# A change to a kernel

A Trainium2 kernel in raw Bass. Each change is traced through the code before it is run; then its result is given, and at the end why.

## The inputs

From the reference program:

~~~python
D_MODEL = 1024
BATCH = 1
SEQ = 512
DEPTH = 1
EPS = 1e-6
SGU_CHUNK = 128
SGU_GROUPS = 8
SGU_WIDTH = D_MODEL
SGU_GROUP_DIM = SGU_WIDTH // SGU_GROUPS
GLA_HEADS = 4
GLA_DK = D_MODEL // 2
GLA_DV = D_MODEL
GLA_HEAD_DK = GLA_DK // GLA_HEADS
GLA_HEAD_DV = GLA_DV // GLA_HEADS
GLA_LOWRANK = 16
GLA_GATE_NORMALIZER = 16.0
GLA_CHUNK = 64
D_FF = -(-(8 * D_MODEL) // (3 * 256)) * 256
IN_SIZES = (SGU_WIDTH, SGU_WIDTH, GLA_DK, GLA_DK, GLA_DV, GLA_DV, GLA_LOWRANK, D_MODEL, D_MODEL)
IN_COLS = 2 * SGU_WIDTH + 2 * GLA_DK + 2 * GLA_DV + GLA_LOWRANK + 2 * D_MODEL
kernel_name = "hybrid_gmlp_gla_gated_merge"
_drawn_inputs = setup_inputs
def setup_inputs(seed: int = 0) -> dict:
    key = jax.random.key(seed)
    ks = jax.random.split(key, 24)
    L = DEPTH
    nrm = jax.random.normal
    def dense(k, fan_in, fan_out):
        return nrm(k, (L, fan_in, fan_out), jnp.float32) * fan_in ** -0.5
    def gain(k, d):
        return 1.0 + 0.05 * nrm(k, (L, d), jnp.float32)
    return {
        "x": nrm(ks[0], (BATCH, SEQ, D_MODEL), jnp.float32),
        "norm1_w": gain(ks[1], D_MODEL),
        "w_in": dense(ks[2], D_MODEL, IN_COLS),
        "b_in": 0.02 * nrm(ks[3], (L, IN_COLS), jnp.float32),
        "sgu_ln_w": gain(ks[4], SGU_WIDTH),
        "sgu_ln_b": 0.02 * nrm(ks[5], (L, SGU_WIDTH), jnp.float32),
        "sgu_w": 0.5 * SGU_CHUNK ** -0.5 * nrm(ks[6], (L, SGU_GROUPS, SGU_CHUNK, SGU_CHUNK), jnp.float32),
        "sgu_b": 1.0 + 0.1 * nrm(ks[7], (L, SGU_GROUPS, SGU_CHUNK), jnp.float32),
        "w_gk2": dense(ks[8], GLA_LOWRANK, GLA_DK),
        "b_gk": 0.1 * nrm(ks[9], (L, GLA_DK), jnp.float32),
        "gla_norm_w": gain(ks[10], GLA_HEAD_DV),
        "w_branch_a": dense(ks[11], SGU_WIDTH, D_MODEL),
        "w_branch_b": dense(ks[12], GLA_DV, D_MODEL),
        "w_out": dense(ks[13], D_MODEL, D_MODEL),
        "norm2_w": gain(ks[14], D_MODEL),
        "w_ffn_gate": dense(ks[15], D_MODEL, D_FF),
        "w_ffn_up": dense(ks[16], D_MODEL, D_FF),
        "w_ffn_down": dense(ks[17], D_FF, D_MODEL),
        "final_norm_w": 1.0 + 0.05 * nrm(ks[18], (D_MODEL,), jnp.float32),
    }
def setup_inputs(seed=0):
    import zlib
    import numpy as np
    out = dict(_drawn_inputs(seed))
    spreads = {}
    factors = {'b_in': 3.514,
     'sgu_ln_w': 8.0,
     'sgu_ln_b': 38.011,
     'b_gk': 4.032,
     'gla_norm_w': 3.379,
     'sgu_b': 2.785,
     'norm2_w': 2.834}
    for name, (base, spread) in spreads.items():
        noise = np.random.default_rng([zlib.crc32(name.encode()), seed]).standard_normal(out[name].shape)
        drawn = base * np.exp(spread * noise) if base else spread * noise
        out[name] = __import__('jax').numpy.asarray(drawn.astype(out[name].dtype))
    for name, factor in factors.items():
        out[name] = (out[name] * factor).astype(out[name].dtype)
    return out
~~~

## The kernel

This version passes the check below. Parts that the changes do not touch are left out, as marked.

~~~python
from contextlib import ExitStack
import numpy as np
import concourse.bass as bass
from concourse import mybir
ALU = mybir.AluOpType
ACT = mybir.ActivationFunctionType
F32 = mybir.dt.float32
F32R = mybir.dt.float32r
BF16 = mybir.dt.bfloat16
U8 = mybir.dt.uint8
P = 128
SEQ = 512
D = 1024
TT = SEQ // P
KD = D // P
HEADS = 4
DK = 128
DV = 256
CHUNK = 64
NCH = SEQ // CHUNK
GROUPS = 8
LOWRANK = 16
DFF = 2816
KF = DFF // P
EPS = 1e-6
GATE_NORM = 16.0
KV_BANKS = (2, 3, 6, 7)
BLK = 2048
HALF = 512
C_U, C_V, C_Q, C_K, C_VG, C_R, C_LR, C_GA, C_GB = 0, 1024, 2048, 2560, 3072, 4096, 5120, 5136, 6160
B_VG = 0
B_QK = 8
B_RU = 12
B_MERGE = 20
B_OUT = 36
B_FFN = 40
FFN_IT = DFF // 256
B_DOWN = B_FFN + 2 * FFN_IT
DOWN_BLKS = KF // 2
N_BLKS = B_DOWN + DOWN_BLKS
K_QK, K_LR, K_R, K_U, K_GA, K_GB, K_BGK, K_GN, K_N1, K_N2, K_END = 0, 8, 9, 17, 25, 33, 41, 45, 47, 55, 63
KB = 1024
BASE = 16512
def build(nc, x, wstream, w_lr, cols, vbias, lnw, lnb, sgub, sgu_wt, w_gk2, ident_d, causal_d, finalw, out):
    with ExitStack() as ctx:
        def sb(name, kb, shape, dtype=F32):
            return nc.alloc_sbuf_tensor_at(name, shape, dtype, offset=BASE + int(kb * KB))
        def sem(name):
            return ctx.enter_context(nc.semaphore(name))
        raw = [sb(f"raw{s}", 8 * s, [P, BLK]) for s in range(2)]
        w_hi = [sb(f"w_hi{s}", 16 + 8 * s, [P, BLK], F32R) for s in range(2)]
        w_lo = [sb(f"w_lo{s}", 32 + 8 * s, [P, BLK], F32R) for s in range(2)]
# ... lines 53 to 58 left out
        hn = sb("hn", 96, [P, 2, D])
# ... lines 60 to 66 left out
        mg_hi = sb("mg_hi", 112, [P, KD, SEQ], F32R)
        mg_lo = sb("mg_lo", 128, [P, KD, SEQ], F32R)
# ... lines 69 to 72 left out
        htmp = [sb(f"htmp{s}", 144 + 4 * s, [P, 2, 4, P]) for s in range(2)]
        xnat = sb("xnat", 160, [P, 2, D])
        xtmp = sb("xtmp", 168, [P, 2, 4, P])
# ... lines 76 to 86 left out
        sct = sb("sct", 178, [P, TT, P])
# ... lines 88 to 106 left out
        keep = sb("keep", 206, [P, SEQ], BF16)
        causal = sb("causal", 207, [P, P], U8)
        par = sb("par", 207.125, [P, K_END])
        small = sb("small", 207.375, [P, 24])
        ms, sd, rstd = small[:, 0:4], small[:, 4:8], small[:, 8:12]
        eps = small[:, 12:13]
        warm = small[:, 13:14]
        first_ms, second_sum = small[:, 16:20], small[:, 20:24]
        decay = small[:, 16:24]
        causal_f = sb("causal_f", 194.5, [P, P])
        bnst = sb("bnst", 194, [P, TT, 2, 6])
        bnag = sb("bnag", 194.25, [P, TT, 2])
        bank = [ctx.enter_context(nc.psum_tensor(f"bank{b}", [P, HALF], F32)) for b in range(8)]
        raw_landed = [sem(f"raw_landed{s}") for s in range(2)]
        hi_ready, lo_ready, block_used = sem("hi_ready"), sem("lo_ready"), sem("block_used")
        x_landed = [sem(f"x_landed{t}") for t in range(TT)]
        h_landed, fw_landed, lr_landed = sem("h_landed"), sem("fw_landed"), sem("lr_landed")
        par_landed, ident_landed, gk2_landed = sem("par_landed"), sem("ident_landed"), sem("gk2_landed")
        vbias_landed, ln_landed = sem("vbias_landed"), sem("ln_landed")
        sgub_landed, swt_landed, causal_landed = sem("sgub_landed"), sem("swt_landed"), sem("causal_landed")
        eps_set, keep_set, ones_set, sct_zeroed = sem("eps_set"), sem("keep_set"), sem("ones_set"), sem("sct_zeroed")
        causal_set = sem("causal_set")
        swt_masked = sem("swt_masked")
        sq_sum, sd_ready, rstd_ready, norm_ready = sem("sq_sum"), sem("sd_ready"), sem("rstd_ready"), sem("norm_ready")
        turned, turned_w, xt_hi_ready, xt_ready = sem("turned"), sem("turned_w"), sem("xt_hi_ready"), sem("xt_ready")
        lr_hi_ready, lr_lo_ready, lr_done, glr_ready = sem("lr_hi_ready"), sem("lr_lo_ready"), sem("lr_done"), sem("glr_ready")
        acc_done, acc_free = sem("acc_done"), sem("acc_free")
        tile_done, tile_free = sem("tile_done"), sem("tile_free")
# ... lines 135 to 141 left out
        scores_done, sct_ready, kv_done, state_ready = sem("scores_done"), sem("sct_ready"), sem("kv_done"), sem("state_ready")
# ... lines 143 to 154 left out
        def wk(t, s):
            return t[s][:, :].rearrange("p (k n) -> p k n", k=KD)
        def wn(t, s):
            return t[s][:, :].rearrange("p (k n) -> p k n", k=2)
        @block.sync
        def _(sp):
            sp.dma_start(xn_in[:, 0, :], x[0:P, :]).then_inc(x_landed[0], 16)
            sp.dma_start(ident[:, :], ident_d).then_inc(ident_landed, 16)
            sp.dma_start(par[:, :], cols).then_inc(par_landed, 16)
            sp.dma_start(raw[0][:, :], wstream[0]).then_inc(raw_landed[0], 16)
            for t in range(1, TT):
                sp.dma_start(xn_in[:, t, :], x[t * P:(t + 1) * P, :]).then_inc(x_landed[t], 16)
            sp.dma_start(raw[1][:, :], wstream[1]).then_inc(raw_landed[1], 16)
            sp.dma_start(vbias_bc[:, :, :].rearrange("p a n -> p (a n)"), vbias.partition_broadcast(P)).then_inc(vbias_landed, 16)
            sp.dma_start(lr_raw[:, :, :], w_lr).then_inc(lr_landed, 16)
            with sp.Fori(1, N_BLKS // 2) as i:
                for s in range(2):
                    sp.wait_ge(hi_ready, i * 2 + (s - 1))
                    sp.wait_ge(lo_ready, i * 2 + (s - 1))
                    sp.dma_start(raw[s][:, :], wstream[bass.ds(i * 2 + s, 1)].rearrange("a p n -> (a p) n")
                                 ).then_inc(raw_landed[s], 16)
            sp.wait_ge(hi_ready, N_BLKS - 2)
            sp.wait_ge(lo_ready, N_BLKS - 2)
            sp.dma_start(raw[0][:, :], wstream[N_BLKS - 1]).then_inc(raw_landed[0], 16)
            for t in range(TT - 1):
                sp.wait_ge(y_ready, 2 * t + 2)
                sp.dma_start(out[t * P:(t + 1) * P, :], h[:, t, :]).then_inc(y_stored, 16)
            for hf in range(2):
                sp.wait_ge(y_ready, 2 * TT - 1 + hf)
                hs = slice(hf * HALF, (hf + 1) * HALF)
                sp.dma_start(out[(TT - 1) * P:TT * P, hs], h[:, TT - 1, hs]).then_inc(y_stored, 16)
            sp.wait_ge(y_stored, 16 * (TT + 1))
        @block.gpsimd
        def _(pool):
            def low(b, s, landed):
                pool.wait_ge(raw_landed[s], landed)
                pool.wait_ge(hi_ready, b + 1)
                pool.tensor_tensor(w_lo[s][:, :], raw[s][:, :], w_hi[s][:, :], ALU.subtract).then_inc(lo_ready, 1)
            low(0, 0, 16)
            low(1, 1, 16)
            pool.wait_ge(swt_landed, 16)
            pool.affine_select(out=swt[:, :, :], in_=swt[:, :, :], compare_op=ALU.is_ge, fill=0.0, base=0,
                               pattern=[[0, GROUPS], [1, P]], channel_multiplier=-1).then_inc(swt_masked, 1)
            with pool.Fori(1, N_BLKS // 2) as i:
                for s in range(2):
                    low(i * 2 + s, s, i * 16 + 16)
            low(N_BLKS - 1, 0, 16 * (N_BLKS // 2 + 1))
        @block.scalar
        def _(a):
            a.wait_ge(eps_set, 1)
            a.activation(warm, eps, ACT.Sqrt)
            def high(b, s, landed):
                a.wait_ge(raw_landed[s], landed)
                a.activation(w_hi[s][:, :], raw[s][:, :], ACT.Copy).then_inc(hi_ready, 1)
            def high2(b, s, used, n):
                a.wait_ge(used, n)
                high(b, s, (b - s) * 8 + 16)
            def stats(src, t, junk, n0):
                a.activation(junk[:, :], src, ACT.Square, accum_out=ms[:, t:t + 1]).then_inc(sq_sum, 1)
                a.wait_ge(sq_sum, n0 + t + 1)
                a.activation(sd[:, t:t + 1], ms[:, t:t + 1], ACT.Sqrt, bias=eps, scale=1.0 / D).then_inc(sd_ready, 1)
            def split_turned(tmp, t, n0):
                for hf in range(2):
                    a.wait_ge(turned_w, n0 + 2 * t + hf + 1)
                    a.activation(xt_hi[:, 4 * hf:4 * hf + 4, t * P:(t + 1) * P], tmp[:, hf], ACT.Copy
                                 ).then_inc(xt_hi_ready, 1)
            for t in range(TT):
                a.wait_ge(x_landed[t], 16)
                stats(xn_in[:, t, :], t, sq_junk0, 0)
                if t == 0:
                    a.dma_start(gk2[:, :], w_gk2).then_inc(gk2_landed, 16)
                    a.dma_start(causal_f[:, :], causal_d).then_inc(causal_landed, 16)
                    a.dma_start(swt[:, :, :], sgu_wt).then_inc(swt_landed, 16)
                if t == 1:
                    high(0, 0, 16)
                if t >= 1:
                    split_turned(xtmp, t - 1, 0)
            high(1, 1, 16)
            split_turned(xtmp, TT - 1, 0)
            a.dma_start(lnw_bc[:, :], lnw.partition_broadcast(P)).then_inc(ln_landed, 16)
            a.dma_start(lnb_bc[:, :], lnb.partition_broadcast(P)).then_inc(ln_landed, 16)
            a.dma_start(sgub_bc[:, :, :].rearrange("p g t -> p (g t)"), sgub.partition_broadcast(P)).then_inc(sgub_landed, 16)
            a.wait_ge(lr_landed, 16)
            a.activation(lr_hi[:, :, :], lr_raw[:, :, :], ACT.Copy).then_inc(lr_hi_ready, 1)
            with a.Fori(0, 2) as i:
                for j in range(4):
                    if j < 3:
# ... lines 242 to 249 left out
            def queries_or_keys(i):
                for j in range(2):
                    for t in range(2):
                        n = 2 * j + t
                        a.wait_ge(tile_done, i * 4 + (n + 1))
                        a.activation(qk[:, i * 4 + n, :], bank[n][:, :], ACT.Identity,
                                     bias=par[:, i * 4 + (K_QK + n):i * 4 + (K_QK + n) + 1]).then_inc(tile_free, 1)
                    high2(i * 2 + (B_QK + 2 + j), j, tile_done, i * 4 + (2 * j + 2))
# ... lines 258 to 266 left out
            a.wait_ge(bnag_ready, TT)
            a.activation(sd[:, :].unsqueeze(2), bnag[:, :, 1:2], ACT.Sqrt, bias=eps).then_inc(vsd_ready, 1)
            queries_or_keys(1)
            with a.Fori(0, HEADS) as i:
                def silu_r(t):
                    a.wait_ge(tile_done, i * 4 + (8 + t + 1))
                    a.activation(yb[:, bass.ds(i * 2 + t, 1), :], bank[t][:, :].unsqueeze(1), ACT.Silu,
                                 bias=par[:, bass.ds(i * 2 + (K_R + t), 1)]).then_inc(tile_free, 1)
# ... lines 275 to 298 left out
                a.wait_ge(ms_done, i + 1)
                a.activation(rs[:, :], bank[2][:, :], ACT.Sqrt, bias=eps).then_inc(osd_ready, 1)
            a.wait_ge(ya_ready, KD)
            for q in range(2):
# ... lines 303 to 306 left out
            with a.Fori(0, KD // 2) as i:
# ... lines 308 to 315 left out
                for t in range(2):
                    a.wait_ge(msum_ready, i * 2 + (t + 1))
                    a.activation(mg_hi[:, bass.ds(i * 2 + t, 1), :], prod_a[:, t:t + 1, :], ACT.Copy
                                 ).then_inc(mg_hi_ready, 1)
            a.wait_ge(branch_done, 2 * KD)
            a.dma_start(h[:, :, :], x.rearrange("(t p) n -> p t n", p=P)).then_inc(h_landed, 16)
            a.dma_start(fw[:, :], finalw.partition_broadcast(P)).then_inc(fw_landed, 16)
            for j in range(3):
                high2(B_OUT + 2 + j, j % 2, block_used, 6 + j + 1)
            def stats_h(t):
                a.wait_ge(acc_free, 24 + 2 * t + 2)
                stats(h[:, t, :], t, sq_junk, TT)
            def normalise_h(t):
                a.wait_ge(rstd_ready, TT + t + 1)
                if t >= 2:
                    a.wait_ge(turned, 2 * (TT + t - 1))
                a.activation(hn[:, t % 2, :], h[:, t, :], ACT.Identity, scale=rstd[:, t:t + 1]).then_inc(norm_ready, 1)
            stats_h(0)
            normalise_h(0)
            stats_h(1)
            normalise_h(1)
            stats_h(2)
            split_turned(htmp[0], 0, 8)
            normalise_h(2)
            split_turned(htmp[1], 1, 8)
            high2(B_FFN + 1, 1, acc_done, 24)
            stats_h(3)
            normalise_h(3)
            split_turned(htmp[0], 2, 8)
            split_turned(htmp[1], 3, 8)
            def gates(i, first=False):
                for t in range(2):
                    a.wait_ge(gate_done, i * 2 + (t + 1))
                    if not first:
                        a.wait_ge(act_ready, i * 2 + (t - 1))
                    a.activation(sil[:, t, :], bank[t][:, :], ACT.Silu).then_inc(sil_ready, 1)
                high2(i * 2 + (B_FFN + 2), 0, gate_done, i * 2 + 2)
                high2(i * 2 + (B_FFN + 3), 1, up_done, i * 2 + 2)
            def act_high(m, s):
                a.activation(ah[s][:, :, :], act[:, bass.ds(m * 2, 2), :], ACT.Copy).then_inc(ah_ready, 1)
            gates(0, True)
            a.wait_ge(act_ready, 2)
            act_high(0, 0)
            with a.Fori(1, FFN_IT) as i:
                gates(i)
            act_high(1, 1)
            high2(B_DOWN + 2, 0, block_used, 9 + 1)
            a.wait_ge(act_ready, KF)
            act_high(2, 0)
            with a.Fori(0, 4) as i:
                for s in range(2):
                    high2(i * 2 + (B_DOWN + 3 + s), 1 - s, block_used, i * 2 + (9 + 2 + s))
                    act_high(i * 2 + (3 + s), 1 - s)
            for t in range(TT):
                a.wait_ge(acc_free, 32 + 2 * t + 1)
                a.activation(sq_junk2[:, 0:HALF], h[:, t, 0:HALF], ACT.Square, accum_out=ms[:, t:t + 1]).then_inc(sq_sum, 1)
                a.wait_ge(sq_sum, 2 * TT + 2 * t + 1)
                a.activation(first_ms[:, t:t + 1], ms[:, t:t + 1], ACT.Identity, bias=eps, scale=1.0 / D
                             ).then_inc(first_ms_ready, 1)
                a.wait_ge(acc_free, 32 + 2 * t + 2)
                a.activation(sq_junk2[:, HALF:D], h[:, t, HALF:D], ACT.Square, accum_out=second_sum[:, t:t + 1]).then_inc(sq_sum, 1)
                a.wait_ge(sq_sum, 2 * TT + 2 * t + 2)
                a.wait_ge(first_ms_ready, t + 1)
                a.activation(sd[:, t:t + 1], second_sum[:, t:t + 1], ACT.Sqrt, bias=first_ms[:, t:t + 1], scale=1.0 / D
                             ).then_inc(sd_ready, 1)
        @block.vector
        def _(v):
            v.memset(eps, EPS).then_inc(eps_set, 1)
            v.memset(keep[:, :], 1.0).then_inc(keep_set, 1)
            v.memset(ones_dv[:, :], 1.0 / DV).then_inc(ones_set, 1)
            v.memset(sct[:, :, :], 0.0).then_inc(sct_zeroed, 1)
            v.wait_ge(keep_set, 1)
            v.memset(keep[:, :].rearrange("p (c t) -> p c t", t=CHUNK)[:, :, 0:1], 0.0).then_inc(keep_set, 1)
            v.wait_ge(par_landed, 16)
            def normalise(dst, src, t, n0):
                v.wait_ge(sd_ready, n0 + t + 1)
                v.reciprocal(rstd[:, t:t + 1], sd[:, t:t + 1]).then_inc(rstd_ready, 1)
                v.wait_ge(rstd_ready, n0 + t + 1)
                if t >= 2:
                    v.wait_ge(turned, 2 * (n0 + t - 1))
                v.tensor_scalar(dst, src, rstd[:, t:t + 1], None, ALU.mult).then_inc(norm_ready, 1)
            def weigh_turned(tmp, t, n0, kw, depth):
                for hf in range(2):
                    n = n0 + 2 * t + hf
                    v.wait_ge(turned, n + 1)
                    if n - n0 >= depth:
                        v.wait_ge(xt_ready, n + 1 - depth)
                    w = par[:, kw + 4 * hf:kw + 4 * hf + 4].unsqueeze(2).broadcast_to([P, 4, P])
                    v.tensor_tensor(tmp[:, hf], bank[2 * t + hf][:, :].rearrange("p (k t) -> p k t", k=4), w, ALU.mult
                                    ).then_inc(turned_w, 1)
            def low_turned(tmp, t, n0):
                for hf in range(2):
                    n = n0 + 2 * t + hf
                    v.wait_ge(xt_hi_ready, n + 1)
                    v.tensor_tensor(xt_lo[:, 4 * hf:4 * hf + 4, t * P:(t + 1) * P], tmp[:, hf],
                                    xt_hi[:, 4 * hf:4 * hf + 4, t * P:(t + 1) * P], ALU.subtract).then_inc(xt_ready, 1)
            normalise(xnat[:, 0, :], xn_in[:, 0, :], 0, 0)
            for t in range(1, TT):
                normalise(xnat[:, t % 2, :], xn_in[:, t, :], t, 0)
                weigh_turned(xtmp, t - 1, 0, K_N1, 2)
                low_turned(xtmp, t - 1, 0)
            weigh_turned(xtmp, TT - 1, 0, K_N1, 2)
            low_turned(xtmp, TT - 1, 0)
            v.wait_ge(lr_hi_ready, 1)
            v.tensor_tensor(lr_lo[:, :, :], lr_raw[:, :, :], lr_hi[:, :, :], ALU.subtract).then_inc(lr_lo_ready, 1)
            v.wait_ge(causal_landed, 16)
            v.tensor_copy(causal[:, :], causal_f[:, :]).then_inc(causal_set, 1)
            v.wait_ge(vbias_landed, 16)
            with v.Fori(0, 2) as i:
                for t in range(TT):
                    for hf in range(2):
# ... lines 427 to 441 left out
            v.wait_ge(zmin_ready, HEADS)
            v.tensor_tensor(g[:, :, :], g[:, :, :], zabs[:, :, :], ALU.subtract).then_inc(g_ready, 1)
            v.wait_ge(vsd_ready, 1)
            v.reciprocal(rstd[:, :], sd[:, :]).then_inc(vrstd_ready, 1)
            v.wait_ge(vrstd_ready, 1)
            v.wait_ge(ln_landed, 32)
            for t in range(TT):
                v.tensor_scalar(vgs[:, 1, t, :], vgs[:, 1, t, :], bnag[:, t, 0:1], rstd[:, t:t + 1],
                                ALU.subtract, ALU.mult).then_inc(vnorm_ready, 1)
            for t in range(TT):
                v.wait_ge(vnorm_ready, t + 1)
# ... lines 453 to 459 left out
            v.wait_ge(sgub_landed, 16)
            v.wait_ge(causal_set, 1)
            with v.Fori(0, HEADS) as i:
                v.tensor_tensor_scan(cum[:, :, :].rearrange("p c t -> p (c t)"), keep[:, :],
# ... lines 464 to 466 left out
                v.tensor_tensor(rest[:, :, :], cum[:, :, CHUNK - 1:CHUNK].broadcast_to([P, NCH, CHUNK]), cum[:, :, :],
                                ALU.subtract).then_inc(rest_ready, 1)
                v.wait_ge(exp_ready, i * 3 + 1)
                v.wait_ge(tile_free, 4 + 8)
                v.tensor_copy(decay.unsqueeze(2), expb[:, :, CHUNK - 1:CHUNK]).then_inc(decayed, 1)
                v.wait_ge(decayed, i * 4 + 1)
                v.scalar_tensor_tensor(expb[:, :, :].rearrange("p c t -> p (c t)"),
                                       qk[:, bass.ds(i, 1), :].rearrange("p a t -> p (a t)"), DK ** -0.5,
                                       expb[:, :, :].rearrange("p c t -> p (c t)"), ALU.mult, ALU.mult).then_inc(decayed, 1)
                v.wait_ge(exp_ready, i * 3 + 2)
                kh = qk[:, bass.ds(i + HEADS, 1), :].rearrange("p a (c t) -> p (a c) t", t=CHUNK)
                v.tensor_tensor(rest[:, :, :], kh, rest[:, :, :], ALU.mult).then_inc(decayed, 1)
                v.wait_ge(exp_ready, i * 3 + 3)
                v.tensor_tensor(cum[:, :, :], kh, cum[:, :, :], ALU.mult).then_inc(decayed, 1)
                for n in range(NCH - 1):
                    if n % 2 == 0:
                        v.wait_ge(kv_done, i * 4 + (n // 2 + 1))
                    kv = bank[KV_BANKS[n % 4]][:, 0:DV]
                    if n == 0:
                        v.wait_ge(scores_done, i + 1)
                        v.tensor_copy(state[:, 0, :], kv).then_inc(state_ready, 1)
                    else:
                        v.wait_ge(state_ready, i * 7 + n)
                        v.scalar_tensor_tensor(state[:, n, :], state[:, n - 1, :], decay[:, n:n + 1], kv,
                                               ALU.mult, ALU.add).then_inc(state_ready, 1)
                    if n == 1:
                        v.copy_predicated(sct[:, :, :], causal[:, :].unsqueeze(1).broadcast_to([P, TT, P]),
                                          bank[5][:, :].rearrange("p (t s) -> p t s", t=TT)).then_inc(sct_ready, 1)
                def gate_mixed(q):
                    v.wait_ge(mixed_done, i * 2 + (q + 1))
                    m = bank[4 - q][:, :].rearrange("p (n t) -> p n t", n=TT)
                    v.tensor_tensor(m, m, sgub_bc[:, bass.ds(i * 2 + q, 1), :].broadcast_to([P, TT, P]), ALU.add
                                    ).then_inc(mixed_biased, 1)
                    v.wait_ge(mixed_biased, i * 2 + (q + 1))
                    v.wait_ge(tile_free, i * 4 + (4 + 8 + 3 + q))
                    yg = ya[:, bass.ds(i * 2 + q, 1), :].rearrange("p a t -> p (a t)")
                    v.tensor_tensor(yg, yg, bank[4 - q][:, :], ALU.mult).then_inc(ya_ready, 1)
                gate_mixed(0)
                v.wait_ge(sq_ready, i * 2 + 2)
                v.tensor_tensor(osq[:, :], osq[:, :], rs[:, :], ALU.add).then_inc(osq_ready, 1)
                gate_mixed(1)
                for q in range(2):
                    yh = yb[:, bass.ds(i * 2 + q, 1), :].rearrange("p a t -> p (a t)")
                    v.scalar_tensor_tensor(yh, bank[6 + q][:, :], par[:, K_GN + q:K_GN + q + 1], yh, ALU.mult, ALU.mult
                                           ).then_inc(yb_scaled, 1)
                v.wait_ge(osd_ready, i + 1)
                v.reciprocal(rs[:, :], rs[:, :]).then_inc(orstd_ready, 1)
# ... lines 514 to 524 left out
            v.wait_ge(y_hi_ready, 4)
            v.tensor_tensor(yb_lo[:, 4:8, :], yb[:, 4:8, :], yb_hi[:, 4:8, :], ALU.subtract).then_inc(branch_free, 1)
            with v.Fori(0, KD // 2) as i:
                v.wait_ge(tile_free, i * 4 + (4 + 24 + 4))
# ... lines 529 to 537 left out
                for q in range(2):
                    v.wait_ge(mg_hi_ready, i * 2 + (q + 1))
                    v.tensor_tensor(mg_lo[:, bass.ds(i * 2 + q, 1), :], prod_a[:, q:q + 1, :],
                                    mg_hi[:, bass.ds(i * 2 + q, 1), :], ALU.subtract).then_inc(branch_free, 1)
            def residual(t, n0):
                for hf in range(2):
                    v.wait_ge(acc_done, n0 + 2 * t + hf + 1)
                    hs = h[:, t, hf * HALF:(hf + 1) * HALF]
                    v.tensor_tensor(hs, bank[2 * t + hf][:, :], hs, ALU.add).then_inc(acc_free, 1)
            v.wait_ge(h_landed, 16)
            def rstd_h(t):
                v.wait_ge(sd_ready, TT + t + 1)
                v.reciprocal(rstd[:, t:t + 1], sd[:, t:t + 1]).then_inc(rstd_ready, 1)
            residual(0, 16)
            rstd_h(0)
            residual(1, 16)
            rstd_h(1)
            residual(2, 16)
            weigh_turned(htmp[0], 0, 8, K_N2, 4)
            rstd_h(2)
            weigh_turned(htmp[1], 1, 8, K_N2, 4)
            low_turned(htmp[0], 0, 8)
            low_turned(htmp[1], 1, 8)
            residual(3, 16)
            rstd_h(3)
            weigh_turned(htmp[0], 2, 8, K_N2, 4)
            low_turned(htmp[0], 2, 8)
            weigh_turned(htmp[1], 3, 8, K_N2, 4)
            low_turned(htmp[1], 3, 8)
            def gated(i):
                for t in range(2):
                    v.wait_ge(sil_ready, i * 2 + (t + 1))
                    v.wait_ge(up_done, i * 2 + (t + 1))
                    v.tensor_tensor(act[:, bass.ds(i * 2 + t, 1), :], bank[2 + t][:, :].unsqueeze(1),
                                    sil[:, t:t + 1, :], ALU.mult).then_inc(act_ready, 1)
            def act_low(m, s):
                v.wait_ge(ah_ready, m + 1)
                v.tensor_tensor(al[s][:, :, :], act[:, bass.ds(m * 2, 2), :], ah[s][:, :, :], ALU.subtract
                                ).then_inc(al_ready, 1)
            gated(0)
            act_low(0, 0)
            with v.Fori(1, FFN_IT) as i:
                gated(i)
            act_low(1, 1)
            act_low(2, 0)
            with v.Fori(0, 4) as i:
                for s in range(2):
                    act_low(i * 2 + (3 + s), 1 - s)
            v.wait_ge(fw_landed, 16)
            def finish(t):
                v.wait_ge(sd_ready, 2 * TT + t + 1)
                v.reciprocal(rstd[:, t:t + 1], sd[:, t:t + 1]).then_inc(rstd_ready, 1)
                v.wait_ge(rstd_ready, 2 * TT + t + 1)
                for hf in range(2):
                    hs = slice(hf * HALF, (hf + 1) * HALF)
                    v.scalar_tensor_tensor(h[:, t, hs], h[:, t, hs], rstd[:, t:t + 1], fw[:, hs], ALU.mult, ALU.mult
                                           ).then_inc(y_ready, 1)
            residual(0, 24)
            for t in range(1, TT):
                finish(t - 1)
                residual(t, 24)
            finish(TT - 1)
        @block.tensor
        def _(pe):
            def turn(src, dst0, t, n0):
                pe.wait_ge(norm_ready, n0 + t + 1)
                for hf in range(2):
                    for k in range(4):
                        c = (4 * hf + k) * P
                        last = pe.transpose(bank[dst0 + hf][:, k * P:(k + 1) * P], src[:, c:c + P], ident[:, :])
                    last.then_inc(turned, 1)
            def arrived(b):
                pe.wait_ge(hi_ready, b + 1)
                pe.wait_ge(lo_ready, b + 1)
            def tile_T(dst, wh, wl, t, rh, rl, ts=slice(0, SEQ)):
                cs = slice(t * P, (t + 1) * P)
                for k in range(KD):
                    pe.matmul(dst, wh[:, k, cs], rh[:, k, ts], start=(k == 0), stop=False)
                    pe.matmul(dst, wh[:, k, cs], rl[:, k, ts], start=False, stop=False)
                    last = pe.matmul(dst, wl[:, k, cs], rh[:, k, ts], start=False, stop=(k == KD - 1))
                return last
            def block_N(s, lh, ll, first, last, before=None, after=None, between=None):
                wh, wl = wn(w_hi, s), wn(w_lo, s)
                for t in range(TT):
                    if before is not None:
                        before(t)
                    for hf in range(2):
                        cs = slice(hf * HALF, (hf + 1) * HALF)
                        for k in range(2):
                            ts = slice(t * P, (t + 1) * P)
                            dst = bank[2 * t + hf][:, :]
                            pe.matmul(dst, lh[:, k, ts], wh[:, k, cs], start=(first and k == 0), stop=False)
                            pe.matmul(dst, lh[:, k, ts], wl[:, k, cs], start=False, stop=False)
                            mm = pe.matmul(dst, ll[:, k, ts], wh[:, k, cs], start=False, stop=(last and k == 1))
                        if last:
                            mm.then_inc(acc_done, 1)
                        if between is not None and hf == 0:
                            between(t)
                    if after is not None:
                        after(t)
                if not last:
                    mm.then_inc(block_used, 1)
# ... lines 640 to 644 left out
            def turned_x(t):
                pe.wait_ge(xt_ready, 2 * t + 2)
            def turn_x(t):
                if t + 2 < TT:
                    turn(xnat[:, t % 2, :], 2 * (t + 2), t + 2, 0)
# ... lines 650 to 653 left out
                def free(t):
                    if b == 4:
                        pe.wait_ge(acc_free, 8 + 2 * t + 2)
# ... lines 657 to 661 left out
            def queries_or_keys(i):
                for j in range(2):
                    arrived(i * 2 + (B_QK + j))
                    for t in range(2):
                        n = 2 * j + t
                        pe.wait_ge(tile_free, i * 4 + (n + 1))
                        tile_T(bank[n][:, :], wk(w_hi, j), wk(w_lo, j), t, xt_hi, xt_lo).then_inc(tile_done, 1)
            pe.wait_ge(acc_free, 8 + 16)
            pe.sem_inc(tile_free, 4)
# ... lines 671 to 679 left out
            with pe.Fori(0, HEADS) as i:
                def gate_tile(j, t):
                    n = 2 * j + t
                    pe.wait_ge(tile_free, i * 4 + (8 + n + 3))
                    tile_T(bank[t][:, :], wk(w_hi, j), wk(w_lo, j), t, xt_hi, xt_lo).then_inc(tile_done, 1)
                def mix(q):
                    w = swt[:, bass.ds(i * 2 + q, 1), :].rearrange("p a t -> p (a t)")
                    for n in range(TT):
                        mm = pe.matmul(bank[4 - q][:, n * P:(n + 1) * P], vns[:, n, q * P:(q + 1) * P], w,
                                       start=True, stop=True)
                    mm.then_inc(mixed_done, 1)
# ... lines 691 to 700 left out
                for t in range(TT):
                    mm = pe.matmul(bank[5][:, t * P:(t + 1) * P], cum[:, 2 * t:2 * t + 2, :].rearrange("p c t -> p (c t)"),
                                   expb[:, 2 * t:2 * t + 2, :].rearrange("p c t -> p (c t)"), start=True, stop=True)
                mm.then_inc(scores_done, 1)
                gate_tile(1, 1)
                pe.wait_ge(ken_ready, i + 1)
                pe.wait_ge(staged, i * 2 + 2)
                for n in range(NCH - 1):
                    if n in (4, 6):
                        pe.wait_ge(state_ready, i * 7 + (n - 2))
                    r0 = (n % 2) * CHUNK
                    mm = pe.matmul(bank[KV_BANKS[n % 4]][:, 0:DV],
                                   ken[r0:r0 + CHUNK, n // 2, :], vst[r0:r0 + CHUNK, n // 2, :], start=True, stop=True)
                    if n % 2 == 1 or n == NCH - 2:
                        mm.then_inc(kv_done, 1)
                mix(0)
                pe.wait_ge(sct_ready, i + 1)
                pe.wait_ge(state_ready, i * 7 + 7)
                for q in range(2):
                    qs = slice(q * P, (q + 1) * P)
                    for t in range(TT):
                        pe.matmul(bank[6 + q][:, t * P:(t + 1) * P], vst[:, t, qs], sct[:, t, :],
                                  start=(t == 0), stop=(t == 0), skip_group_check=True)
                        for n in (2 * t, 2 * t + 1):
                            if n > 0:
                                mm = pe.matmul(bank[6 + q][:, n * CHUNK:(n + 1) * CHUNK], state[:, n - 1, qs], expb[:, n, :],
                                               start=False, stop=True, skip_group_check=True)
                    mm.then_inc(o_done, 1)
                mix(1)
                pe.wait_ge(osq_ready, i + 1)
                pe.matmul(bank[2][:, :], ones_dv[:, :], osq[:, :], start=True, stop=True).then_inc(ms_done, 1)
            pe.wait_ge(tile_free, 4 + 24)
            with pe.Fori(0, KD // 2) as i:
                for j in range(2):
                    arrived(i * 4 + (B_MERGE + j))
                    for t in range(2):
# ... lines 737 to 740 left out
                        if n == 3:
                            pe.wait_ge(ya_ready, KD)
                        tile_T(bank[n][:, :], wk(w_hi, j), wk(w_lo, j), t, xt_hi, xt_lo).then_inc(tile_done, 1)
                pe.wait_ge(branch_free, i * 2 + 1)
                for j, (yh, yl) in enumerate(((ya_hi, ya_lo), (yb_hi, yb_lo))):
                    arrived(i * 4 + (B_MERGE + 2 + j))
                    for t in range(2):
                        tile_T(bank[4 + 2 * j + t][:, :], wk(w_hi, j), wk(w_lo, j), t, yh, yl).then_inc(branch_done, 1)
            pe.wait_ge(tile_free, 4 + 40)
            for j in range(4):
                arrived(B_OUT + j)
                pe.wait_ge(branch_free, 2 * j + 3)
                ks = slice(2 * j, 2 * j + 2)
                def products_read(t):
                    if j == 0 and t >= 2:
                        pe.wait_ge(prod_ready, 2 * KD - 2 + 2 * (t - 2))
                def turn_first(t):
                    if j == 3 and t == 2:
                        turn(hn[:, 0, :], 0, 0, TT)
                def turn_second(t):
                    if j == 3 and t == 3:
                        turn(hn[:, 1, :], 2, 1, TT)
                block_N(j % 2, mg_hi[:, ks, :], mg_lo[:, ks, :], j == 0, j == 3, products_read, turn_first, turn_second)
            s0, s1 = slice(0, SEQ // 2), slice(SEQ // 2, SEQ)
            arrived(B_FFN)
            pe.wait_ge(xt_ready, 8 + 4)
            for t in range(2):
                tile_T(bank[t][:, s0], wk(w_hi, 0), wk(w_lo, 0), t, xt_hi, xt_lo, s0)
                turn(hn[:, t, :], 4 + 2 * t, 2 + t, TT)
            arrived(B_FFN + 1)
            for t in range(2):
                tile_T(bank[2 + t][:, s0], wk(w_hi, 1), wk(w_lo, 1), t, xt_hi, xt_lo, s0)
            pe.wait_ge(xt_ready, 16)
            for t in range(2):
                tile_T(bank[t][:, s1], wk(w_hi, 0), wk(w_lo, 0), t, xt_hi, xt_lo, s1).then_inc(gate_done, 1)
            for t in range(2):
                tile_T(bank[2 + t][:, s1], wk(w_hi, 1), wk(w_lo, 1), t, xt_hi, xt_lo, s1).then_inc(up_done, 1)
            with pe.Fori(1, FFN_IT) as i:
                arrived(i * 2 + B_FFN)
                for t in range(2):
                    pe.wait_ge(sil_ready, i * 2 + (t - 1))
                    tile_T(bank[t][:, :], wk(w_hi, 0), wk(w_lo, 0), t, xt_hi, xt_lo).then_inc(gate_done, 1)
                arrived(i * 2 + (B_FFN + 1))
                for t in range(2):
                    pe.wait_ge(act_ready, i * 2 + (t - 1))
                    tile_T(bank[2 + t][:, :], wk(w_hi, 1), wk(w_lo, 1), t, xt_hi, xt_lo).then_inc(up_done, 1)
            def down(m, s, first=False, last=False):
                arrived(m + B_DOWN)
                pe.wait_ge(al_ready, m + 1)
                def free(t):
                    if first and t == 0:
                        pe.wait_ge(sil_ready, KF)
                    if first and t == 1:
                        pe.wait_ge(act_ready, KF)
                block_N(s, ah[s], al[s], first, last, free)
# ... lines 796 to 801 left out
def _t_block(w, c0):
    return w[:, c0:c0 + 256].reshape(KD, P, 256).transpose(1, 0, 2).reshape(P, BLK)
def _n_block(w, j, c0=0):
    return w[256 * j:256 * (j + 1), c0:c0 + D].reshape(2, P, D).transpose(1, 0, 2).reshape(P, BLK)
def _tiles(v):
    return v.reshape(-1, P).T
def kernel(x, norm1_w, w_in, b_in, sgu_ln_w, sgu_ln_b, sgu_w, sgu_b, w_gk2, b_gk, gla_norm_w,
# ... lines 809 to 831 left out
    causal = ((tok[:, None] <= tok[None, :]) & (tok[:, None] // CHUNK == tok[None, :] // CHUNK)).astype(np.float32)
# ... lines 833 to 848 left out
    aps = {k: nc.dram_tensor(k, a.shape, mybir.dt.from_np(a.dtype), kind="ExternalInput").ap() for k, a in arrays.items()}
    aps["out"] = nc.dram_tensor("out", (SEQ, D), F32, kind="ExternalOutput").ap()
# ... lines 851 to 854 left out
~~~

## The check

Each version is built for the chip and then run in the instruction-level simulator with its race detector on. The run must end, and the outputs must be finite and agree with the reference within bounds. A version can fail by a data race, a semaphore race, a deadlock, NaN or inf, wrong values, a read of memory that it has not written, or a refusal by the build. The simulator fills memory that was never written with NaN and refuses most reads of bytes that still belong to an earlier tile.

## Change 1, to the kernel above

~~~diff
--- before.py
+++ after.py
@@ -110,7 +110,8 @@
         small = sb("small", 207.375, [P, 24])
         ms, sd, rstd = small[:, 0:4], small[:, 4:8], small[:, 8:12]
         eps = small[:, 12:13]
-        warm = small[:, 13:14]
+        scores_seen = sb("scores_seen", 207.5, [P, 1])
+        warm = [small[:, 13 + n:14 + n] for n in range(3)]
         first_ms, second_sum = small[:, 16:20], small[:, 20:24]
         decay = small[:, 16:24]
         causal_f = sb("causal_f", 194.5, [P, P])
@@ -118,6 +119,7 @@
         bnag = sb("bnag", 194.25, [P, TT, 2])
         bank = [ctx.enter_context(nc.psum_tensor(f"bank{b}", [P, HALF], F32)) for b in range(8)]
         raw_landed = [sem(f"raw_landed{s}") for s in range(2)]
+        first_half_low, second_half_low = sem("first_half_low"), sem("second_half_low")
         hi_ready, lo_ready, block_used = sem("hi_ready"), sem("lo_ready"), sem("block_used")
         x_landed = [sem(f"x_landed{t}") for t in range(TT)]
         h_landed, fw_landed, lr_landed = sem("h_landed"), sem("fw_landed"), sem("lr_landed")
@@ -125,7 +127,7 @@
         vbias_landed, ln_landed = sem("vbias_landed"), sem("ln_landed")
         sgub_landed, swt_landed, causal_landed = sem("sgub_landed"), sem("swt_landed"), sem("causal_landed")
         eps_set, keep_set, ones_set, sct_zeroed = sem("eps_set"), sem("keep_set"), sem("ones_set"), sem("sct_zeroed")
-        causal_set = sem("causal_set")
+        causal_set, seen = sem("causal_set"), sem("seen")
         swt_masked = sem("swt_masked")
         sq_sum, sd_ready, rstd_ready, norm_ready = sem("sq_sum"), sem("sd_ready"), sem("rstd_ready"), sem("norm_ready")
         turned, turned_w, xt_hi_ready, xt_ready = sem("turned"), sem("turned_w"), sem("xt_hi_ready"), sem("xt_ready")
@@ -190,19 +192,32 @@
                 pool.wait_ge(raw_landed[s], landed)
                 pool.wait_ge(hi_ready, b + 1)
                 pool.tensor_tensor(w_lo[s][:, :], raw[s][:, :], w_hi[s][:, :], ALU.subtract).then_inc(lo_ready, 1)
-            low(0, 0, 16)
+            def low_shared(b, s, landed, n):
+                pool.wait_ge(raw_landed[s], landed)
+                pool.wait_ge(hi_ready, b + 1)
+                pool.tensor_tensor(w_lo[s][:, 0:D], raw[s][:, 0:D], w_hi[s][:, 0:D], ALU.subtract
+                                   ).then_inc(first_half_low, 1)
+                pool.wait_ge(first_half_low, n)
+                pool.wait_ge(second_half_low, n)
+                pool.sem_inc(lo_ready, 1)
+            low_shared(0, 0, 16, 1)
             low(1, 1, 16)
             pool.wait_ge(swt_landed, 16)
             pool.affine_select(out=swt[:, :, :], in_=swt[:, :, :], compare_op=ALU.is_ge, fill=0.0, base=0,
                                pattern=[[0, GROUPS], [1, P]], channel_multiplier=-1).then_inc(swt_masked, 1)
-            with pool.Fori(1, N_BLKS // 2) as i:
+            with pool.Fori(1, B_FFN // 2 + 1) as i:
+                for s in range(2):
+                    low(i * 2 + s, s, i * 16 + 16)
+            low_shared(B_FFN + 2, 0, 8 * (B_FFN + 4), 2)
+            low(B_FFN + 3, 1, 8 * (B_FFN + 4))
+            with pool.Fori(B_FFN // 2 + 2, N_BLKS // 2) as i:
                 for s in range(2):
                     low(i * 2 + s, s, i * 16 + 16)
             low(N_BLKS - 1, 0, 16 * (N_BLKS // 2 + 1))
         @block.scalar
         def _(a):
             a.wait_ge(eps_set, 1)
-            a.activation(warm, eps, ACT.Sqrt)
+            a.activation(warm[0], eps, ACT.Sqrt)
             def high(b, s, landed):
                 a.wait_ge(raw_landed[s], landed)
                 a.activation(w_hi[s][:, :], raw[s][:, :], ACT.Copy).then_inc(hi_ready, 1)
@@ -225,11 +240,11 @@
                     a.dma_start(gk2[:, :], w_gk2).then_inc(gk2_landed, 16)
                     a.dma_start(causal_f[:, :], causal_d).then_inc(causal_landed, 16)
                     a.dma_start(swt[:, :, :], sgu_wt).then_inc(swt_landed, 16)
-                if t == 1:
                     high(0, 0, 16)
                 if t >= 1:
                     split_turned(xtmp, t - 1, 0)
-            high(1, 1, 16)
+                if t == 2:
+                    high(1, 1, 16)
             split_turned(xtmp, TT - 1, 0)
             a.dma_start(lnw_bc[:, :], lnw.partition_broadcast(P)).then_inc(ln_landed, 16)
             a.dma_start(lnb_bc[:, :], lnb.partition_broadcast(P)).then_inc(ln_landed, 16)
@@ -322,6 +337,7 @@
             a.dma_start(fw[:, :], finalw.partition_broadcast(P)).then_inc(fw_landed, 16)
             for j in range(3):
                 high2(B_OUT + 2 + j, j % 2, block_used, 6 + j + 1)
+            a.activation(warm[1], eps, ACT.Sqrt)
             def stats_h(t):
                 a.wait_ge(acc_free, 24 + 2 * t + 2)
                 stats(h[:, t, :], t, sq_junk, TT)
@@ -334,10 +350,10 @@
             normalise_h(0)
             stats_h(1)
             normalise_h(1)
+            split_turned(htmp[0], 0, 8)
             stats_h(2)
-            split_turned(htmp[0], 0, 8)
+            split_turned(htmp[1], 1, 8)
             normalise_h(2)
-            split_turned(htmp[1], 1, 8)
             high2(B_FFN + 1, 1, acc_done, 24)
             stats_h(3)
             normalise_h(3)
@@ -366,6 +382,7 @@
                 for s in range(2):
                     high2(i * 2 + (B_DOWN + 3 + s), 1 - s, block_used, i * 2 + (9 + 2 + s))
                     act_high(i * 2 + (3 + s), 1 - s)
+            a.activation(warm[2], eps, ACT.Sqrt)
             for t in range(TT):
                 a.wait_ge(acc_free, 32 + 2 * t + 1)
                 a.activation(sq_junk2[:, 0:HALF], h[:, t, 0:HALF], ACT.Square, accum_out=ms[:, t:t + 1]).then_inc(sq_sum, 1)
@@ -409,10 +426,18 @@
                     v.wait_ge(xt_hi_ready, n + 1)
                     v.tensor_tensor(xt_lo[:, 4 * hf:4 * hf + 4, t * P:(t + 1) * P], tmp[:, hf],
                                     xt_hi[:, 4 * hf:4 * hf + 4, t * P:(t + 1) * P], ALU.subtract).then_inc(xt_ready, 1)
+            def low_second_half(b, s, landed):
+                v.wait_ge(raw_landed[s], landed)
+                v.wait_ge(hi_ready, b + 1)
+                v.tensor_tensor(w_lo[s][:, D:BLK], raw[s][:, D:BLK], w_hi[s][:, D:BLK], ALU.subtract
+                                ).then_inc(second_half_low, 1)
             normalise(xnat[:, 0, :], xn_in[:, 0, :], 0, 0)
+            weigh_turned(xtmp, 0, 0, K_N1, 2)
+            low_second_half(0, 0, 16)
             for t in range(1, TT):
                 normalise(xnat[:, t % 2, :], xn_in[:, t, :], t, 0)
-                weigh_turned(xtmp, t - 1, 0, K_N1, 2)
+                if t >= 2:
+                    weigh_turned(xtmp, t - 1, 0, K_N1, 2)
                 low_turned(xtmp, t - 1, 0)
             weigh_turned(xtmp, TT - 1, 0, K_N1, 2)
             low_turned(xtmp, TT - 1, 0)
@@ -478,20 +503,20 @@
                 v.tensor_tensor(rest[:, :, :], kh, rest[:, :, :], ALU.mult).then_inc(decayed, 1)
                 v.wait_ge(exp_ready, i * 3 + 3)
                 v.tensor_tensor(cum[:, :, :], kh, cum[:, :, :], ALU.mult).then_inc(decayed, 1)
+                v.wait_ge(scores_done, i + 1)
+                v.memset(scores_seen[:, :], 0.0).then_inc(seen, 1)
+                v.copy_predicated(sct[:, :, :], causal[:, :].unsqueeze(1).broadcast_to([P, TT, P]),
+                                  bank[5][:, :].rearrange("p (t s) -> p t s", t=TT)).then_inc(sct_ready, 1)
                 for n in range(NCH - 1):
                     if n % 2 == 0:
                         v.wait_ge(kv_done, i * 4 + (n // 2 + 1))
                     kv = bank[KV_BANKS[n % 4]][:, 0:DV]
                     if n == 0:
-                        v.wait_ge(scores_done, i + 1)
                         v.tensor_copy(state[:, 0, :], kv).then_inc(state_ready, 1)
                     else:
                         v.wait_ge(state_ready, i * 7 + n)
                         v.scalar_tensor_tensor(state[:, n, :], state[:, n - 1, :], decay[:, n:n + 1], kv,
                                                ALU.mult, ALU.add).then_inc(state_ready, 1)
-                    if n == 1:
-                        v.copy_predicated(sct[:, :, :], causal[:, :].unsqueeze(1).broadcast_to([P, TT, P]),
-                                          bank[5][:, :].rearrange("p (t s) -> p t s", t=TT)).then_inc(sct_ready, 1)
                 def gate_mixed(q):
                     v.wait_ge(mixed_done, i * 2 + (q + 1))
                     m = bank[4 - q][:, :].rearrange("p (n t) -> p n t", n=TT)
@@ -501,9 +526,9 @@
                     v.wait_ge(tile_free, i * 4 + (4 + 8 + 3 + q))
                     yg = ya[:, bass.ds(i * 2 + q, 1), :].rearrange("p a t -> p (a t)")
                     v.tensor_tensor(yg, yg, bank[4 - q][:, :], ALU.mult).then_inc(ya_ready, 1)
-                gate_mixed(0)
                 v.wait_ge(sq_ready, i * 2 + 2)
                 v.tensor_tensor(osq[:, :], osq[:, :], rs[:, :], ALU.add).then_inc(osq_ready, 1)
+                gate_mixed(0)
                 gate_mixed(1)
                 for q in range(2):
                     yh = yb[:, bass.ds(i * 2 + q, 1), :].rearrange("p a t -> p (a t)")
@@ -552,11 +577,11 @@
             rstd_h(0)
             residual(1, 16)
             rstd_h(1)
+            weigh_turned(htmp[0], 0, 8, K_N2, 4)
             residual(2, 16)
-            weigh_turned(htmp[0], 0, 8, K_N2, 4)
+            low_turned(htmp[0], 0, 8)
+            weigh_turned(htmp[1], 1, 8, K_N2, 4)
             rstd_h(2)
-            weigh_turned(htmp[1], 1, 8, K_N2, 4)
-            low_turned(htmp[0], 0, 8)
             low_turned(htmp[1], 1, 8)
             residual(3, 16)
             rstd_h(3)
@@ -574,6 +599,7 @@
                 v.wait_ge(ah_ready, m + 1)
                 v.tensor_tensor(al[s][:, :, :], act[:, bass.ds(m * 2, 2), :], ah[s][:, :, :], ALU.subtract
                                 ).then_inc(al_ready, 1)
+            low_second_half(B_FFN + 2, 0, 8 * (B_FFN + 4))
             gated(0)
             act_low(0, 0)
             with v.Fori(1, FFN_IT) as i:
@@ -593,10 +619,13 @@
                     v.scalar_tensor_tensor(h[:, t, hs], h[:, t, hs], rstd[:, t:t + 1], fw[:, hs], ALU.mult, ALU.mult
                                            ).then_inc(y_ready, 1)
             residual(0, 24)
-            for t in range(1, TT):
-                finish(t - 1)
-                residual(t, 24)
-            finish(TT - 1)
+            finish(0)
+            residual(1, 24)
+            residual(2, 24)
+            finish(1)
+            residual(3, 24)
+            finish(2)
+            finish(3)
         @block.tensor
         def _(pe):
             def turn(src, dst0, t, n0):
@@ -713,9 +742,7 @@
                                    ken[r0:r0 + CHUNK, n // 2, :], vst[r0:r0 + CHUNK, n // 2, :], start=True, stop=True)
                     if n % 2 == 1 or n == NCH - 2:
                         mm.then_inc(kv_done, 1)
-                mix(0)
                 pe.wait_ge(sct_ready, i + 1)
-                pe.wait_ge(state_ready, i * 7 + 7)
                 for q in range(2):
                     qs = slice(q * P, (q + 1) * P)
                     for t in range(TT):
@@ -723,9 +750,12 @@
                                   start=(t == 0), stop=(t == 0), skip_group_check=True)
                         for n in (2 * t, 2 * t + 1):
                             if n > 0:
+                                if q == 0:
+                                    pe.wait_ge(state_ready, i * 7 + n)
                                 mm = pe.matmul(bank[6 + q][:, n * CHUNK:(n + 1) * CHUNK], state[:, n - 1, qs], expb[:, n, :],
                                                start=False, stop=True, skip_group_check=True)
                     mm.then_inc(o_done, 1)
+                mix(0)
                 mix(1)
                 pe.wait_ge(osq_ready, i + 1)
                 pe.matmul(bank[2][:, :], ones_dv[:, :], osq[:, :], start=True, stop=True).then_inc(ms_done, 1)
@@ -754,13 +784,10 @@
                 def products_read(t):
                     if j == 0 and t >= 2:
                         pe.wait_ge(prod_ready, 2 * KD - 2 + 2 * (t - 2))
-                def turn_first(t):
-                    if j == 3 and t == 2:
-                        turn(hn[:, 0, :], 0, 0, TT)
-                def turn_second(t):
-                    if j == 3 and t == 3:
-                        turn(hn[:, 1, :], 2, 1, TT)
-                block_N(j % 2, mg_hi[:, ks, :], mg_lo[:, ks, :], j == 0, j == 3, products_read, turn_first, turn_second)
+                def turn_h(t):
+                    if j == 3 and t >= 2:
+                        turn(hn[:, t - 2, :], 2 * (t - 2), t - 2, TT)
+                block_N(j % 2, mg_hi[:, ks, :], mg_lo[:, ks, :], j == 0, j == 3, products_read, None, turn_h)
             s0, s1 = slice(0, SEQ // 2), slice(SEQ // 2, SEQ)
             arrived(B_FFN)
             pe.wait_ge(xt_ready, 8 + 4)
~~~

### Trace

1. The diff, hunk by hunk.
 - `warm` becomes three one-column views of `small` (columns 13 to 15); new tensor `scores_seen` at 207.5 KB.
 - New semaphores `first_half_low`, `second_half_low`, `seen`.
 - Pool: `low_shared` for blocks 0 and 42; the Fori is split.
 - Scalar: `high(0)` and `high(1)` move, warm Sqrts are added, `split_turned(htmp..)` moves.
 - Vector: `low_second_half`, an earlier `weigh_turned`, `copy_predicated` moved ahead of the kv loop behind a `scores_seen` memset, `gate_mixed(0)` after the `osq` add, htmp order, finish/residual order.
 - Tensor: `mix(0)` moves after the output matmuls; `pe.wait_ge(state_ready, i * 7 + 7)` is replaced by per-n waits when `q == 0`; `turn_h` runs in the `between` slot.

2. Space. `small` starts at 207.375 KB = byte 212352 and takes 96 bytes, ending at 212448. `scores_seen` starts at 212480 and takes 4 bytes. With BASE 16512 its end is 228996, below 224 KiB = 229376. `warm` columns 13 to 15 stay clear of `first_ms` at 16. The views are sound.

3. Shared low part, block numbers. B_FFN = 40. The first Fori runs i = 1 to 20, blocks 2 to 41. Then come 42 and 43, both waiting `8 * 44` = 352; the old formula gives 21 * 16 + 16 = 352. The second Fori starts at i = 22, block 44. N_BLKS = 40 + 22 + 11 = 73, so the tail is block 72. The sequence is complete.

4. Is `lo_ready` published before both halves are written? Pool waits `first_half_low >= n` and `second_half_low >= n` with n = 1 then 2, then does `sem_inc`. Both increments are attached to the engine instructions, so they mark completion. Does Vector overwrite `w_lo[0]` while TensorE reads block 40? It waits `hi_ready >= 43`; `high2(B_FFN + 2, 0, gate_done, 2)` runs only after the second gate tile, the last reader of slot 0. Ordered.

5. Can Vector's new wait stall the start? `low_second_half(0, 0, 16)` needs `hi_ready` 1, which Scalar now issues at t = 0 after `stats(0)`, which needs only x0 and `eps_set`. `weigh_turned(xtmp, 0, ...)` needs `turned` 2, from the turn of tile 0 gated on `norm_ready` 1. The first turns on TensorE are left out (partly left out: kernel), but the turn of x0 needs nothing from tile 1. Scalar at t = 1 does stats, then `split_turned(xtmp, 0)`, fed by `turned_w` 1 and 2. `high(1)` follows at t = 2. No cycle shows.

6. For block 42, Vector waits `hi_ready` 43 before `gated(0)`. Scalar reaches it after `gates(0, True)`, which needs only `gate_done` 2. TensorE's first gate and up tiles need no `act_ready`. No cycle.

7. Tail of attention, TensorE side. Per head, kv matmuls n = 0 to 6 write `bank[KV_BANKS[n % 4]][:, 0:DV]` with KV_BANKS = (2, 3, 6, 7): banks 2, 3, 6, 7, 2, 3, 6. Waits on reuse: before n = 4 `state_ready >= 7i + 2`, before n = 6 `state_ready >= 7i + 4`. So the n = 2 value in bank 6 (third state step) is read before n = 6 rewrites bank 6.

8. Who reads the n = 6 value in bank 6, and when? Vector's last trip, `scalar_tensor_tensor(state[:, 6, :], ..., kv, ...)`, reads `bank[6][:, 0:256]` after `kv_done >= 4i + 4` and `state_ready >= 7i + 6`, and raises `state_ready` to 7i + 7. In the old code TensorE waited for that value before its first output matmul.

9. What holds the first output matmul now? After the kv loop comes `pe.wait_ge(sct_ready, i + 1)`, then q = 0, t = 0: `pe.matmul(bank[6 + q][:, 0:128], vst..., sct..., start=(t == 0)...)`. That is bank 6, columns 0 to 127, with start set. The first new wait, `pe.wait_ge(state_ready, i * 7 + n)` with n = 1, comes after this write.

10. Does `sct_ready` supply the order by itself? Formerly `copy_predicated` sat at n == 1, and was not enough either; the removed wait did the work. Now it precedes the whole kv loop on Vector, so `sct_ready` i + 1 says nothing about any state. TensorE's strongest knowledge at that write is `state_ready >= 7i + 4`, from its wait before kv n = 6. That covers states 0 to 3 only, and Vector still owes states 4, 5 and 6.

11. Middle trips. n = 2 at t = 1 waits 7i + 2; n = 6 at t = 3 waits 7i + 6, meaning state 5 is ready. Only n = 7 waits 7i + 7. Hence the bank 6 writes for t = 0 to 3, including the t = 3 score matmul at columns 384 to 511, are all issued without the state 6 read being ordered before them. The t = 0 and t = 1 ones land on the very columns 0 to 255 that hold kv n = 6.

12. Does another edge exist? TensorE's other waits in the region (`ken_ready`, `staged`) precede the kv loop. Vector's read waits on `kv_done` 4i + 4 and nothing after it; no increment follows the read except the one not waited for. TensorE write and Vector read of bank 6 are therefore unordered, already at i = 0. The PSUM page of the Trainium skill says hardware does not arbitrate a TensorE write against a VectorE read of one bank and quadrant: it raises a collision, so software must order them.

13. Bank 7 for comparison: kv n = 3 is its only use, and q = 1 runs after the n = 7 wait of q = 0, so it closes.

14. `copy_predicated` itself reads bank 5 after `scores_done` i + 1, and bank 5 gets no kv write. `sct` from the previous head was last read before `o_done`; Vector's previous `sq_ready` wait concerns the squares that follow it, though those Scalar lines are left out. The memset of `scores_seen` writes private bytes.

15. `mix(0)` writes bank 4 and `mix(1)` bank 3, both after state 7i + 7, so bank 3's kv n = 5 is read. `gate_mixed(0)` after the `osq` add needs only `sq_ready`, and TensorE's mixes do not wait on `osq_ready`, so no cycle is visible.

16. `turn_h` at t = 2 writes banks 0 and 1 after `norm_ready` TT + 1, which Scalar reaches after `acc_free` 26, when `residual(0)` has read them. Vector's new htmp order: weigh 0, residual 2 (`acc_done` from t = 2), low 0, weigh 1. Scalar's `split_turned(htmp[0])` precedes `stats_h(2)`, matching. `finish(1)` after `residual(2)` keeps `y_ready` and `acc_free` in tile order. All close.

17. Weighing: the one fault is bank 6. It exists on every schedule as a missing edge, in the first head, well before any output is compared. Wrong values could follow from the overwritten kv n = 6, but the detector should report the unordered pair first. The forecast is a data race on PSUM bank 6 between the first output matmul and Vector's state 6 read.

Verdict before the run: it fails with a data race (chance of passing: 3 in 100).

### Result

The version failed with a data race.

~~~text
PsumBankConflict: PSUM bank conflict (core 0): DVE READ(bank6) and the earlier PE WRITE(bank6) both use PSUM bank 6, partitions 0-31, and nothing orders them: the earlier instruction is PE instruction #756 and engine DVE is only synchronized with PE instructions through #747.
Prior Instruction I-2303 :  PE Matmult out=[dt.float32@bank6_set+384:[[512, 128], [1, 128]]] in=[dt.float32@sct_92_set+384:[[512, 128], [1, 128]], dt.float32@vst_93_set+768:[[1024, 128], [1, 128]]] start_tensor_calc=False stop_tensor_calc=False tile_size=(128, 128) tile_position=(0, 0) 
Current Instruction I-1128 : DVE TensorScalarPtr wait:S[state_ready]>=R[DVE_tmp_1125] out=[dt.float32@state_95_set+1536:[[1792, 128], [1, 256]]] in=[dt.float32@state_95_set+1280:[[1792, 128], [1, 256]], dt.float32@small_115_set+22:[[24, 128], [1, 1]], dt.float32@bank6_set:[[512, 128], [1, 256]]] op0=AluOpType.mult reverse0=False op1=AluOpType.add reverse1=False apply_transpose=False is_tensor_scalar_addr=False is_scalar_tensor_tensor=True is_tensor_tensor_scan=False negate_second_output=False  update:S[state_ready]++1
~~~

## Trying a fix

Steps 9 to 12 found it: PE #756, the t = 3 score matmul at bank6+384, is unordered with the DVE step writing state+1536, state 6, which reads bank6. Kv n = 6 can use bank 7, last read by state 3, keeping the new per-n waits.

~~~diff
--- before.py
+++ after.py
@@ -25,5 +25,5 @@
 EPS = 1e-6
 GATE_NORM = 16.0
-KV_BANKS = (2, 3, 6, 7)
+KV_BANKS = (2, 3, 6, 7, 2, 3, 7)
 BLK = 2048
 HALF = 512
@@ -511,5 +511,5 @@
                     if n % 2 == 0:
                         v.wait_ge(kv_done, i * 4 + (n // 2 + 1))
-                    kv = bank[KV_BANKS[n % 4]][:, 0:DV]
+                    kv = bank[KV_BANKS[n]][:, 0:DV]
                     if n == 0:
                         v.tensor_copy(state[:, 0, :], kv).then_inc(state_ready, 1)
@@ -739,5 +739,5 @@
                         pe.wait_ge(state_ready, i * 7 + (n - 2))
                     r0 = (n % 2) * CHUNK
-                    mm = pe.matmul(bank[KV_BANKS[n % 4]][:, 0:DV],
+                    mm = pe.matmul(bank[KV_BANKS[n]][:, 0:DV],
                                    ken[r0:r0 + CHUNK, n // 2, :], vst[r0:r0 + CHUNK, n // 2, :], start=True, stop=True)
                     if n % 2 == 1 or n == NCH - 2:
~~~

TensorE's wait for 7i + 4 before kv n = 6 covers both the last kv read of bank 6 (state 2) and bank 7's earlier read (state 3). The q = 1 outputs enter bank 7 only after 7i + 7. No space or count changes. The remaining risk is a second fault: `gate_mixed(0)` now follows `osq_ready`, so a left-out bank 4 writer could have lost an edge. A pass is likely. Chance of passing: 84 in 100.

The patched version passed the check.

The pass confirms that kv n = 6 in bank 7 removes the race; it was not run on a chip. The fault is cured with no added wait: the per-n waits stay. The bank 4 doubt leaned on left-out lines and no race was reported there. No run tested the change's other hunks alone.

## Why change 1 failed

The PSUM page of the Trainium skill sets the rule: two engines' accesses to one bank and quadrant need an order, even in disjoint columns. Before the change, `pe.wait_ge(state_ready, i * 7 + 7)` stood ahead of every output matmul and gave it. On hardware the t = 0 and t = 1 matmuls could also overwrite the unread kv value.

The trace in hindsight. Steps 9 to 11 decided it.

Step 6 is false in "gates(0, True), which needs only `gate_done` 2": the block 42 `high2` stands inside `gates`, which afterwards also waits for `up_done` 2. The no-cycle finding stands.

Step 11 is too wide in "are all issued": the n = 7 write to bank 6 at t = 3 does wait for 7i + 7, as the step's own "Only n = 7 waits 7i + 7" says. The other q = 0 writes are unordered, as it finds.

Step 12 is false in "no increment follows the read except the one not waited for": that increment is awaited at n = 7, after the four `sct` writes, and Vector makes others later. Its "nothing after it" holds only for signals from TensorE, since the read also waits for `state_ready` 7i + 6, as step 8 says.

Step 15 is too narrow in "needs only `sq_ready`": that is the one need the move adds, while `gate_mixed` itself still waits for `mixed_done`, `mixed_biased` and `tile_free`. Its no-cycle finding stands.

Step 17 named the first output matmul; the message names the t = 3 one, which step 11 includes. Steps 5 and 14 leaned on left-out lines. The patched version's pass settles the open deadlock doubts in the simulator. No second fault was named.

To carry over. When one wait before a loop is split into waits per step, check which PSUM banks and quadrants the loop's instructions touch before each new wait, and whether another engine's access to any of them has lost its order.
